# A change to a kernel

A Trainium2 kernel in raw Bass for eight cores. Each change is traced through the code before it is run; then its result is given, and at the end why.

## The inputs

From the reference program:

~~~python
D_MODEL = 1024
BATCH = 8
SEQ = 8192
DEPTH = 1
DEC_BATCH = 16
DEC_SEQ = 32
PAST_LEN = 4096
CHUNK = 64
N_META = 16
CONV_DIM = D_MODEL // 2
CONV_W = 3
N_HEADS = 8
N_KV_HEADS = 2
HEAD_DIM = 64
GROUP = N_HEADS // N_KV_HEADS
Q_DIM = N_HEADS * HEAD_DIM
KV_DIM = N_KV_HEADS * HEAD_DIM
MIX_DIM = CONV_DIM + Q_DIM
IN_DIM = 3 * CONV_DIM + Q_DIM + 2 * KV_DIM
WINDOW = 128
WIN_CHUNKS = WINDOW // CHUNK
N_BUCKETS = 32
MAX_DISTANCE = 128
D_FF = 4 * D_MODEL
EPS = 1e-6
SPLITS = [CONV_DIM, 2 * CONV_DIM, 3 * CONV_DIM, 3 * CONV_DIM + Q_DIM, 3 * CONV_DIM + Q_DIM + KV_DIM]
kernel_name = "hybrid_conv_swa_sink_stream_step"
def setup_inputs(seed: int = 0) -> dict:
    key = jax.random.key(seed)
    ks = jax.random.split(key, 20)
    n_win = min(WINDOW, PAST_LEN)
    f32 = jnp.float32
    nrm = lambda k, s, sc: jax.random.normal(k, s, f32) * sc
    gain = lambda k, s: 1.0 + 0.02 * jax.random.normal(k, s, f32)
    return {
        "x_prompt": nrm(ks[0], (BATCH, SEQ, D_MODEL), 1.0),
        "x_sample": nrm(ks[1], (DEC_BATCH, DEC_SEQ, D_MODEL), 1.0),
        "cache_k": nrm(ks[2], (DEPTH, DEC_BATCH, n_win, N_KV_HEADS, HEAD_DIM), 1.0),
        "cache_v": nrm(ks[3], (DEPTH, DEC_BATCH, n_win, N_KV_HEADS, HEAD_DIM), 1.0),
        "cache_meta_k": nrm(ks[4], (DEPTH, DEC_BATCH, N_META, N_KV_HEADS, HEAD_DIM), 1.0),
        "cache_meta_v": nrm(ks[5], (DEPTH, DEC_BATCH, N_META, N_KV_HEADS, HEAD_DIM), 1.0),
        "state_conv": nrm(ks[6], (DEPTH, DEC_BATCH, CONV_W - 1, CONV_DIM), 1.0),
        "meta_tokens": nrm(ks[7], (N_META, D_MODEL), 1.0),
        "norm_mix": gain(ks[8], (DEPTH, D_MODEL)),
        "w_in": nrm(ks[9], (DEPTH, D_MODEL, IN_DIM), D_MODEL ** -0.5),
        "conv_w": nrm(ks[10], (DEPTH, CONV_W, CONV_DIM), CONV_W ** -0.5),
        "attn_sinks": nrm(ks[11], (DEPTH, N_HEADS), 0.5),
        "rel_bias_table": nrm(ks[12], (N_BUCKETS, N_HEADS), 0.2),
        "norm_conv_out": gain(ks[13], (DEPTH, CONV_DIM)),
        "norm_attn_out": gain(ks[14], (DEPTH, Q_DIM)),
        "w_out": nrm(ks[15], (DEPTH, MIX_DIM, D_MODEL), MIX_DIM ** -0.5),
        "norm_mlp": gain(ks[16], (DEPTH, D_MODEL)),
        "w_up": nrm(ks[17], (DEPTH, D_MODEL, D_FF), D_MODEL ** -0.5),
        "w_down": nrm(ks[18], (DEPTH, D_FF, D_MODEL), D_FF ** -0.5),
        "norm_final": gain(ks[19], (D_MODEL,)),
    }
~~~

## The kernel

This version passes the check below. Parts that the changes do not touch are left out, as marked.

~~~python
import contextlib
import math
import numpy as np
import concourse.bass as bass
import concourse.mybir as mybir
from concourse.bass_utils import run_bass_kernel_spmd
F32 = mybir.dt.float32
BF16 = mybir.dt.bfloat16
AF = mybir.ActivationFunctionType
ALU = mybir.AluOpType
AX = mybir.AxisListType
D = 1024
# ... lines 13 to 16 left out
D_FF = 4096
# ... lines 18 to 22 left out
def _t5_bucket_np(rp):
    rp = np.asarray(rp, dtype=np.int32)
    nb = 16
    max_exact = 8
    ret = np.where(rp > 0, nb, 0)
    n = np.abs(rp)
    nf = np.maximum(n, 1).astype(np.float32)
    large = max_exact + (np.log(nf / np.float32(max_exact)) / np.float32(math.log(128 / max_exact))
                         * np.float32(nb - max_exact)).astype(np.int32)
    large = np.minimum(large, nb - 1)
    return ret + np.where(n < max_exact, n, large)
def _onehot_const():
    oh = np.zeros((32, GLEN + 1), np.float32)
    j = np.arange(GLEN)
    oh[_t5_bucket_np(j - 255), j] = 1.0
    return oh
def _mirror_const():
    m = np.zeros((128, 192), np.float32)
# ... lines 41 to 50 left out
class Signals:
    def __init__(self):
        self.at = {}
        self.n = {}
        self.sem = {}
    def did(self, kind, key=None, by=1):
        self.n[kind] = self.n.get(kind, 0) + by
        self.at[kind, key] = self.n[kind]
        return self.sem.get(kind), by
    def on(self, kind, key=None):
        return self.sem.get(kind), self.at.get((kind, key), 1)
class Plan:
    MM = 0.216
    def __init__(self, s_tok):
        self.NP = (s_tok - 512) // 512 + 2
        assert s_tok == 512 * (self.NP - 1) and self.NP >= 3
# ... lines 67 to 72 stand in the diff
        self.conv_done = set()
        self.lay()
        self.order = {e: [s[2] for s in sorted(v)] for e, v in self.steps.items()}
        self.xb_use = {}
        uses = [k for k in self.order["act"] if k[0] in ("A", "G", "J")]
        self.xb_use = {k: i for i, k in enumerate(uses)}
        self.xb_list = uses
    def tiles(self, p):
        return 3 if p == 0 else 2 if p == self.NP - 1 else 4
    def prompt_tiles(self, p):
        return 2 if p in (0, self.NP - 1) else 4
    def rows(self, p, s):
# ... lines 85 to 93 left out
    def kv_rows(self, p):
        if p == 0:
            return [("meta", 0, 16), ("s0", 272, 32), ("s1", 304, 32)]
        if p == self.NP - 1:
            return [("last", 128, 128)]
        return []
    def put(self, e, t, *label):
        self.steps[e].append((t, len(self.steps[e]), label))
    def later(self, t, dur, *label):
        self.timed.append((t, len(self.timed), dur, label))
        self.timed.sort()
    def pe(self, dur, label):
# ... lines 106 to 111 stand in the diff
            self.put("act", end + 0.1, *label)
            if kind == "kv":
                self.put("sp", end + 2.0, *label)
        elif kind == "c":
            self.put("act", end + 0.1, "cc", *key)
# ... lines 117 to 133 stand in the diff
            self.later(end + 1.5, 0.3, "Z", *key)
        elif kind == "Z":
            self.put("act", end + 0.1, "r2", *key)
            p, t = key
            for half in range(2):
                self.later(end + 1.5, 4 * self.MM, "OC", p, t, half)
                self.later(end + 1.5, 4 * self.MM, "OA", p, t, half)
        elif kind in ("OC", "OA"):
            self.put("dve", end + 0.1, "hc" if kind == "OC" else "ha", *key)
            if kind == "OA" and key[2] == 1:
                p, t, _ = key
                if p == 0 or p - 1 in self.up_done:
                    self.mlp_norm(end + 2.0, p, t)
                else:
                    self.held.append((p, t))
        elif kind == "up":
            self.put("act", end + 0.1, "ru", *key)
            self.put("dve", end + 0.8, "sq", *key)
            q, ph, f = key
            if ph == 1 and f == 15:
                self.up_done.add(q)
                for i, (p, t) in enumerate(self.held):
                    self.mlp_norm(end + 0.5 + 2 * i, p, t)
                self.held = []
            if f % 4 == 3:
                self.slot_free[16 * q + 8 * ph + f // 4] = end
        elif kind == "dn":
            self.put("dve", end + 0.1, "da", *key)
            q, ph, half, s = key
            if s == self.tiles(q) - 1:
                for part in range(2):
                    self.slot_free[16 * q + 8 * ph + 4 + 2 * half + part] = end
            if ph == 1 and half == 1:
                self.put("act", end + 1.5, "J", q, s)
                self.put("dve", end + 3.5, "J", q, s)
                self.put("pool", end + 5.2, "Y", q, s)
                if q + 2 < self.NP:
                    for r in ([s, 3] if (q, s) == (0, 2) else [s]):
                        if r < self.tiles(q + 2):
                            self.put("pool", end + 14.0, "X", q + 2, r)
    def mlp_norm(self, at, p, t):
        self.put("act", at, "G", p, t)
        self.put("dve", at + 1.9, "G", p, t)
        self.put("sp", at + 3.4, "G", p, t)
    def next_timed(self):
# ... lines 179 to 184 stand in the diff
            self.pe(dur, label)
    def mains(self, p):
        out = []
        if p < self.NP:
            w = 8 * self.MM * self.width(p) / 512
            out += [(w, ("K", p))] + [(w, ("q", p, j)) for j in range(4)] + [(w, ("V", p))]
            out += [(1.0, ("kv", p, i)) for i in range(len(self.kv_rows(p)))]
            for j in range(4):
                out += [(w, (what, p, j)) for what in ("c", "u", "b")]
        q = p - 1
        if q >= 0:
            w = 8 * self.MM * self.tokens(q) / 512
            for ph in range(2):
                out += [(w, ("up", q, ph, f)) for f in range(16)]
                out += [(16 * self.MM, ("dn", q, ph, half, s)) for half in range(2) for s in range(self.tiles(q))]
        return out
    def lay(self):
        for i, (s, _, _) in enumerate(self.norm_subs(0)):
            self.put("act", 5.0 + 4 * i, "A", 0, s)
            self.put("dve", 7.0 + 4 * i, "A", 0, s)
            self.put("sp", 8.5 + 4 * i, "A", 0, s)
        for p in range(self.NP + 1):
            begin = self.now
            mains = self.mains(p)
# ... lines 209 to 215 stand in the diff
                for i in range(n):
# ... lines 217 to 225 stand in the diff
                    if p >= 1:
                        self.put("pool", at - 13.0, "XS", p + 1, s)
                    self.put("act", at, "A", p + 1, s)
                    self.put("dve", at + 1.9, "A", p + 1, s)
                    self.put("sp", at + 3.4, "A", p + 1, s)
            for dur, label in mains:
                while self.timed and self.timed[0][0] <= self.now:
                    self.next_timed()
                self.pe(dur, label)
            while self.timed:
                self.now = max(self.now, self.timed[0][0])
                self.next_timed()
        for n in range(16 * self.NP):
            self.put("pool", 40.0 + n if n < 4 else self.slot_free[n - 4] + 0.2, "W", n)
def build(S_TOK):
    plan = Plan(S_TOK)
    NP = plan.NP
    nc = bass.Bass("TRN2", target_bir_lowering=False)
    G = Signals()
    did, on = G.did, G.on
    def din(name, shape, dt=F32):
        return nc.dram_tensor(name, list(shape), dt, kind="ExternalInput").ap()
    def dout(name, shape, dt=F32):
        return nc.dram_tensor(name, list(shape), dt, kind="ExternalOutput").ap()
    xp_d = din("xp", [S_TOK, D])
    xs_d = din("xs", [64, D])
    ck_d = din("ck", [128, 2, 128])
    cv_d = din("cv", [128, 2, 128])
    cmk_d = din("cmk", [16, 2, 128])
    cmv_d = din("cmv", [16, 2, 128])
    sconv_d = din("sconv", [128, 4, 2, 2])
    meta_d = din("meta", [16, D])
    gmix_d = din("gmix", [1, D])
    gmlp_d = din("gmlp", [1, D])
    gfin_d = din("gfin", [1, D])
    gcv_d = din("gcv", [128, 4])
    gatt_d = din("gatt", [128, 4])
    convw_d = din("convw", [128, 4, 3])
    sinks_d = din("sinks", [1, 8])
# ... lines 265 to 274 stand in the diff
    pv_d = dout("pv", [128, 128])
    pmk_d = dout("pmk", [16, 128])
    pmv_d = dout("pmv", [16, 128])
    pconv_d = dout("pconv", [128, 4, 2])
    sk_d = dout("sk", [64, 128])
    sv_d = dout("sv", [64, 128])
    sconvo_d = dout("sconvo", [128, 4, 2, 2])
    gscr = nc.dram_tensor("gscr", [8, GLEN + 1], BF16, kind="Internal").ap()
    w_s = nc.dram_tensor("w_s", [16, 128, 8, 512], BF16, kind="Internal").ap()
    with contextlib.ExitStack() as st:
        def sb(name, shape, dt):
            return st.enter_context(nc.sbuf_tensor("s_" + name, list(shape), dt))
        def ps(name, shape, dt):
            return st.enter_context(nc.psum_tensor("p_" + name, list(shape), dt))
        bank = [ps("bank%d" % i, [128, 512], F32) for i in range(4)]
# ... lines 290 to 292 left out
        WIN = sb("WIN", [128, 6, 8, 384], BF16)
        WOUT = sb("WOUT", [128, 8, D], BF16)
# ... lines 295 to 298 left out
        xh = [[sb("xh%d%d" % (p, s), [128, D], F32) for s in range(4)] for p in range(2)]
        gmix = sb("gmix", [128, D], F32)
        gmlp = sb("gmlp", [128, D], F32)
        gfin = sb("gfin", [128, D], F32)
        xb = [sb("xb%d" % i, [128, D], BF16) for i in range(2)]
        stage = sb("stage", [128, D], F32)
# ... lines 305 to 312 left out
        tmp = [sb("tmp%d" % i, [128, 512], F32) for i in range(2)]
# ... lines 314 to 317 left out
        ycsq = [sb("ycsq%d" % i, [128, 512], BF16) for i in range(2)]
        yaT = sb("yaT", [128, 4, 128], BF16)
        sq = sb("sq", [128, 4, 128], BF16)
        PP = [sb("PP%d" % i, [128, 2, 256], BF16) for i in range(2)]
        PT = [sb("PT%d" % i, [128, 4, 128], BF16) for i in range(3)]
# ... lines 323 to 344 left out
        kvst = {"meta": tmp[0][:, 0:256], "s0": rt[1][:, 0:256], "s1": rt[1][:, 256:512], "last": stage[:, 0:256]}
# ... lines 346 to 350 left out
        def col(kind, p, s, i):
            c = (("A", "G", "J").index(kind) * 8 + (p % 2) * 4 + s) * 3 + i
# ... lines 353 to 362 left out
        def pair_no(p, t, j):
            before = sum(plan.tiles(x) for x in range(p))
# ... lines 365 to 369 left out
        def up_no(q, ph, f):
            return q * 32 + ph * 16 + f
        ups = [(q, ph, f) for q in range(NP) for ph in range(2) for f in range(16)]
        convs = [(p, j) for p in range(NP) for j in range(4)]
# ... lines 374 to 391 left out
        def xb_before(label):
            n = plan.xb_use[label]
# ... lines 394 to 396 left out
            if kind == "J":
                return None
            return ("xt%d" % s if kind == "A" else "ht%d" % s), p
        def conv_parts(p, j):
            u = uc[j % 2]
            if p:
                T = plan.width(p)
                return [(slice(0, T), u[:, 2:2 + T], [u[:, i:i + T] for i in range(3)], slice(0, T), slice(0, T))]
            sam = u[:, 274:342].rearrange("p (a w) -> p a w", a=2)
            return [(slice(0, 272), u[:, 2:274], [u[:, 16 + i:272 + i] for i in range(3)], slice(16, 272), slice(0, 256)),
                    (slice(272, 336), sam[:, :, 2:34], [sam[:, :, i:i + 32] for i in range(3)], slice(272, 336),
                     slice(256, 320))]
        def shaped(ap, like):
            return ap.rearrange("p (a w) -> p a w", a=2) if len(like.shape) == 3 else ap
        bank_of = {}
        def pe_program(e):
# ... lines 413 to 415 left out
            def take(key, emptied):
# ... lines 417 to 420 left out
                bank_of[key] = r
                free[r] = emptied
                return bank[r]
            def wcols(bl):
                return bl // 3, (bl % 3) * 128
            def block(key, p, bl, emptied):
                W = plan.width(p)
                out = take(key, emptied)
                piece, c = wcols(bl)
                if p == 0:
                    e.wait_ge(*on("win%d" % piece))
                for k in range(8):
                    ins = e.matmul(out[:, 0:W], lhsT=WIN[:, piece, k, c:c + 128], rhs=xsT[:, k, 0:W], start=(k == 0),
                                   stop=(k == 7))
                ins.then_inc(*did("ip", key))
            def tables():
# ... lines 437 to 446 left out
            def K(p):
                for s, _, _ in plan.norm_subs(p):
# ... lines 449 to 452 left out
            def V(p):
                out = take(("V", p), ("vc", p))
                for t in range(plan.prompt_tiles(p)):
                    for k in range(8):
                        ins = e.matmul(out[:, t * 128:t * 128 + 128], lhsT=xsT[:, k, q0(p, t):q0(p, t) + 128],
                                       rhs=WIN[:, 0, k, 128:256], start=(k == 0), stop=(k == 7))
                ins.then_inc(*did("ip", ("V", p)))
            def kv(p, i):
                name, c0, n = plan.kv_rows(p)[i]
                out = take(("kv", name), ("kvc", name))
                for k in range(8):
                    ins = e.matmul(out[0:n, 0:256], lhsT=xsT[:, k, c0:c0 + n], rhs=WIN[:, 0, k, 0:256], start=(k == 0),
# ... lines 465 to 468 left out
            def u(p, j):
                block(("u", p, j), p, 7 + 3 * j, ("cu", (p, j)))
            def b(p, j):
                block(("b", p, j), p, 8 + 3 * j, ("yb", (p, j)))
            def zc(p, j):
                e.wait_ge(*on("ysq", (p, j)))
                if fetched:
                    e.wait_ge(*on(*fetched[-1]))
                for t in range(plan.tiles(p)):
                    n = plan.rows(p, t)
                    ins = e.matmul(zcol(p, t, 0)[0:n, :], lhsT=ycsq[j % 2][:, t * 128:t * 128 + n], rhs=ones[:],
                                   start=(j + t == 0), stop=(j == 3), skip_group_check=True)
                ins.then_inc(*did("zc", (p, j)))
            def S(p, t, j):
# ... lines 483 to 485 left out
                if n:
                    e.wait_ge(*on("nr", pairs[n - 1]))
# ... lines 488 to 507 left out
            def PV(p, t, j):
                n = pair_no(p, t, j)
                pt = PT[n % 3]
                if j == 0:
                    e.wait_ge(*on("vc", p))
                    if n:
                        e.wait_ge(*on("ya", tiles[tile_no(p, t) - 1]))
# ... lines 515 to 518 left out
                e.wait_ge(*on("pt%d" % (n % 3), n))
                for h in range(2):
                    rows, cols = slice(64 * h, 64 * h + 64), slice(64 * h, 64 * h + 64)
                    for w in range(2):
                        if (p, t) == (0, 2):
                            for s in range(2):
                                ins = e.matmul(OO[rows, j, 32 * s:32 * s + 32], lhsT=Vsm[:, s, w, cols],
                                               rhs=pt[:, 2 * h + w, 32 * s:32 * s + 32], start=(j + w + s == 0), stop=False,
                                               skip_group_check=True)
                        else:
                            ins = e.matmul(OO[rows, j, :], lhsT=VV[:, t + w, cols], rhs=pt[:, 2 * h + w, :],
                                           start=(j + w == 0), stop=False, skip_group_check=True)
                ins.then_inc(*did("pv", (p, t, j)))
            def M(p, t):
                n = tile_no(p, t)
                e.wait_ge(*on("pm%d" % (n % 2), n))
# ... lines 535 to 547 left out
            def Z(p, t):
# ... lines 549 to 553 left out
                for j in range(4):
                    ins = e.matmul(zcol(p, t, 1)[0:n, :], lhsT=sq[:, j, 0:n], rhs=ones[:], start=False, stop=(j == 3),
                                   skip_group_check=True)
                ins.then_inc(*did("za", (p, t)))
            def OC(p, t, half):
                n = plan.rows(p, t)
                e.wait_ge(*on("yct", (p, 3)))
                if p == 0:
                    e.wait_ge(*on("wout"))
                out = take(("OC", p, t, half), ("hc", (p, t, half)))
                for k in range(4):
                    ins = e.matmul(out[0:n, :], lhsT=ycT[:, k, t * 128:t * 128 + n],
                                   rhs=WOUT[:, k, half * 512:half * 512 + 512], start=(k == 0), stop=(k == 3))
                ins.then_inc(*did("op", ("C", p, t, half)))
            def OA(p, t, half):
                n = plan.rows(p, t)
                e.wait_ge(*on("ya", (p, t)))
                out = take(("OA", p, t, half), ("ha", (p, t, half)))
                for k in range(4):
                    ins = e.matmul(out[0:n, :], lhsT=yaT[:, k, 0:n], rhs=WOUT[:, 4 + k, half * 512:half * 512 + 512],
                                   start=(k == 0), stop=(k == 3))
                ins.then_inc(*did("op", ("A", p, t, half)))
            def up(q, ph, f):
                n = 16 * q + 8 * ph + f // 4
                T = plan.tokens(q)
                if ph == 0 and f == 0:
# ... lines 580 to 582 left out
                out = take(("up", q, ph, f), ("ru", (q, ph, f)))
                for k in range(8):
                    ins = e.matmul(out[:, 0:T], lhsT=ring[n % 4][:, k, (f % 4) * 128:(f % 4) * 128 + 128],
                                   rhs=h1nT[:, k, 0:T], start=(k == 0), stop=(k == 7))
                ins.then_inc(*did("up", (q, ph, f)))
            def dn(q, ph, half, s):
                n = 16 * q + 8 * ph + 4 + 2 * half
                m = plan.rows(q, s)
                out = take(("dn", q, ph, half, s), ("da", (q, ph, half, s)))
                e.wait_ge(*on("w%d" % (n % 4), n))
                for f in range(16):
                    if half == 0 and s == 0:
                        e.wait_ge(*on("sq", (q, ph, f)))
# ... lines 596 to 599 left out
                ins.then_inc(*did("dn", (q, ph, half, s)))
# ... lines 601 to 604 left out
            go = dict(T=tables, K=K, q=q, V=V, kv=kv, c=c, u=u, b=b, zc=zc, S=S, PV=PV, M=M, Z=Z, OC=OC, OA=OA, up=up, dn=dn)
            for step in plan.order["pe"]:
                go[step[0]](*step[1:])
        def act_program(e):
            def norm(kind, p, s, n, src):
# ... lines 610 to 614 left out
                e.activation(out=junk[0:n, :], in_=src, func=AF.Square, accum_out=col(kind, p, s, 0)[0:n, :]).then_inc(
                    *did("ns", key))
                e.wait_ge(*on("ns", key))
                e.activation(out=col(kind, p, s, 1)[0:n, :], in_=col(kind, p, s, 0)[0:n, :], func=AF.Ln, scale=1.0 / D,
# ... lines 619 to 622 left out
            def A(p, s):
                n = {a: c for a, _, c in plan.norm_subs(p)}[s]
                src, event = x_src(p, s)
                e.wait_ge(*on(*event))
                norm("A", p, s, n, src[0:n, :])
            def G_(p, s):
                n = plan.rows(p, s)
                e.wait_ge(*on("ha", (p, s, 1)))
                norm("G", p, s, n, xh[p % 2][s][0:n, :])
            def J(p, s):
                n = plan.rows(p, s)
                e.wait_ge(*on("da", (p, 1, 1, s)))
                norm("J", p, s, n, xh[p % 2][s][0:n, :])
            def K(p):
                src = bank[bank_of["K", p]]
                e.wait_ge(*on("ip", ("K", p)))
                if p == 0:
                    e.wait_ge(*on("zero"))
                    e.activation(out=KM[:, 0:16], in_=src[:, 0:16], func=AF.Copy)
                    e.activation(out=KTs[:, :, 128:160], in_=src[:, 272:336].rearrange("p (s c) -> p s c", s=2), func=AF.Copy)
                    e.activation(out=KT[:, 128:384], in_=src[:, 16:272], func=AF.Copy).then_inc(*did("kt", p))
# ... lines 644 to 646 left out
                T, Tb = plan.width(p), 128 * plan.prompt_tiles(p - 1)
                e.activation(out=KT[:, 0:128], in_=KT[:, Tb:Tb + 128], func=AF.Copy).then_inc(*did("kp", p))
                e.wait_ge(*on("kp", p))
                e.activation(out=KT[:, 128:128 + T], in_=src[:, 0:T], func=AF.Copy).then_inc(*did("kt", p))
            def q(p, j):
                W = plan.width(p)
# ... lines 653 to 655 left out
                e.activation(out=qT[:, j, 0:W], in_=bank[bank_of["q", p, j]][:, 0:W], func=AF.Copy, scale=0.125).then_inc(
                    *did("qc", (p, j)))
            def V(p):
# ... lines 659 to 668 left out
                e.activation(out=VV[:, 1:1 + n, :], in_=bank[bank_of["V", p]][:, 0:n * 128].rearrange(
                    "p (t c) -> p t c", t=n), func=AF.Copy).then_inc(*did("vc", p))
            def kv(p, i):
                name, _, n = plan.kv_rows(p)[i]
                src = bank[bank_of["kv", name]]
                e.wait_ge(*on("ip", ("kv", name)))
                if name == "meta":
                    e.wait_ge(*on("gv"))
                    e.activation(out=vmb[:], in_=src[0:16, 128:256], func=AF.Copy).then_inc(*did("vn", name))
                elif name != "last":
                    e.activation(out=Vsm[0:32, i - 1, 1, :], in_=src[0:32, 128:256], func=AF.Copy).then_inc(*did("vn", name))
                e.activation(out=kvst[name][0:n, :], in_=src[0:n, 0:256], func=AF.Copy).then_inc(*did("kvc", name))
            def cc(p, j):
                m = 4 * p + j
                src = bank[bank_of["c", p, j]]
                e.wait_ge(*on("ip", ("c", p, j)))
                if m >= 2:
                    e.wait_ge(*on("yb", convs[m - 2]))
                for cols, to, _, _, _ in conv_parts(p, j):
                    ins = e.activation(out=to, in_=shaped(src[:, cols], to), func=AF.Copy)
                ins.then_inc(*did("cc", (p, j)))
            def ct(p, j):
                e.wait_ge(*on("cu", (p, j)))
                e.wait_ge(*on("small"))
                for _, _, taps, _, res in conv_parts(p, j):
                    ins = e.activation(out=shaped(tmp[j % 2][:, res], taps[0]), in_=taps[0], func=AF.Copy,
                                       scale=convw[:, j, 0:1])
                ins.then_inc(*did("ct", (p, j)))
            def cy(p, j):
# ... lines 698 to 710 stand in the diff
                e.wait_ge(*on("mx", (p, t, j)))
                for h in range(2):
                    e.activation(out=SS[0:r, h, 0:KW], in_=SS[0:r, h, 0:KW], func=AF.Exp,
                                 bias=acol(n, 0, h)[0:r, :], accum_out=acol(n, 1, h)[0:r, :]).then_inc(
                                     *did("ex", (p, t, j, h)))
            def oq(p, t):
                n = plan.rows(p, t)
                m = tile_no(p, t)
                e.wait_ge(*on("ov", (p, t)))
                if m:
                    e.wait_ge(*on("za", tiles[m - 1]))
                e.activation(out=sq[:, :, 0:n], in_=OO[:, :, 0:n], func=AF.Square).then_inc(*did("osq", (p, t)))
            def r2(p, t):
                n = plan.rows(p, t)
                e.wait_ge(*on("za", (p, t)))
                e.wait_ge(*on("zc", (p, 3)))
                if p >= 2 and t < plan.tiles(p - 2):
                    e.wait_ge(*on("ha", (p - 2, t, 1)))
# ... lines 729 to 733 left out
            def ru(q, ph, f):
                n = up_no(q, ph, f)
                T = plan.tokens(q)
                e.wait_ge(*on("up", (q, ph, f)))
                if n >= 2:
                    e.wait_ge(*on("sq", ups[n - 2]))
# ... lines 740 to 743 left out
                e.activation(out=rt[n % 2][:, 0:T], in_=bank[bank_of["up", q, ph, f]][:, 0:T], func=AF.Relu).then_inc(
                    *did("ru", (q, ph, f)))
            go = dict(A=A, G=G_, J=J, K=K, q=q, V=V, kv=kv, cc=cc, ct=ct, cy=cy, ex=ex, oq=oq, r2=r2, ru=ru)
            for step in plan.order["act"]:
                go[step[0]](*step[1:])
        def dve_program(e):
# ... lines 750 to 761 left out
            def tables():
                for c in range(4):
                    e.wait_ge(*on("bm", c))
                    src = bank[bank_of["bias", c]][:].rearrange("p (h c) -> p h c", h=2)
                    e.tensor_copy(out=bias[:, 2 * c:2 * c + 2, 0:256], in_=src).then_inc(*did("bs", c))
                for c in range(4):
                    e.wait_ge(*on("bm", 4 + c))
                    src = bank[bank_of["biass", c]][0:64, :].rearrange("p (h c) -> p h c", h=2)
                    e.tensor_copy(out=BS[0:64, 2 * c:2 * c + 2, 0:256], in_=src).then_inc(*did("bs", 4 + c))
# ... lines 771 to 788 left out
            def norm(kind, p, s, n, src, gain, out, event):
                e.wait_ge(*on("rs", (kind, p, s)))
                e.scalar_tensor_tensor(out=out, in0=src, scalar=col(kind, p, s, 2)[0:n, :], in1=gain[0:n, :], op0=ALU.mult,
                                       op1=ALU.mult).then_inc(*did(event, (p, s)))
            def A(p, s):
                n = {a: c for a, _, c in plan.norm_subs(p)}[s]
                src, _ = x_src(p, s)
                norm("A", p, s, n, src[0:n, :], gmix, xb[plan.xb_use["A", p, s] % 2][0:n, :], "xn")
            def G_(p, s):
                n = plan.rows(p, s)
                norm("G", p, s, n, xh[p % 2][s][0:n, :], gmlp, xb[plan.xb_use["G", p, s] % 2][0:n, :], "hn")
            def J(p, s):
                n = plan.rows(p, s)
                xx = xh[p % 2][s][0:n, :]
                norm("J", p, s, n, xx, gfin, xx, "y")
            def cu(p, j):
                u = uc[j % 2]
                src = bank[bank_of["u", p, j]]
                parts = conv_parts(p, j)
# ... lines 808 to 813 left out
                    sam = u[:, 274:342].rearrange("p (a w) -> p a w", a=2)
                    e.tensor_copy(out=sam[:, :, 0:2], in_=sctx[:, j, :, :])
                e.wait_ge(*on("ip", ("u", p, j)))
                for cols, to, _, _, _ in parts:
                    ins = e.tensor_tensor(out=to, in0=shaped(src[:, cols], to), in1=to, op=ALU.mult)
                ins.then_inc(*did("cu", (p, j)))
                e.wait_ge(*on("cu", (p, j)))
                T = 272 if p == 0 else plan.width(p)
                if p == 0:
                    e.tensor_copy(out=sctxo[:, j, :, :], in_=sam[:, :, 32:34]).then_inc(*did("sctxo", j))
                e.tensor_copy(out=ctx[:, j, :], in_=u[:, T:T + 2]).then_inc(*did("ctx", (p, j)))
# ... lines 825 to 831 stand in the diff
                        o = shaped(t[:, res], taps[i])
# ... lines 833 to 839 stand in the diff
                ins.then_inc(*did("yb", (p, j)))
            def mx(p, t, j):
                n = pair_no(p, t, j)
                r = plan.rows(p, t)
                table_ = B0 if (p, t) == (0, 0) else BS if (p, t) == (0, 2) else bias
                for h in range(2):
                    e.wait_ge(*on("sc", (p, t, j, h)))
                e.tensor_tensor(out=SS[0:r, :, 0:KW], in0=SS[0:r, :, 0:KW], in1=table_[0:r, j:j + 5:4, 0:KW],
                                op=ALU.add).then_inc(*did("sb", n))
                e.wait_ge(*on("sb", n))
                e.tensor_reduce(out=acol(n, 0, 0, 2)[0:r, :], in_=SS[0:r, :, 0:KW], axis=AX.X, op=ALU.max,
                                negate=True).then_inc(*did("mx", (p, t, j)))
            def nr(p, t, j):
# ... lines 853 to 858 left out
                if n >= 2:
                    e.wait_ge(*on("pt%d" % ((n - 2) % 3), n - 2))
                if j == 0 and m >= 2:
                    e.wait_ge(*on("pm%d" % (m % 2), m - 2))
# ... lines 863 to 865 left out
                e.tensor_tensor(out=PP[n % 2][0:r, :, :], in0=SS[0:r, :, 0:256], in1=inv.to_broadcast([r, 2, 256]),
                                op=ALU.mult).then_inc(*did("nr", (p, t, j)))
            def ya(p, t):
# ... lines 869 to 871 left out
                if m:
                    e.wait_ge(*on("op", ("A",) + tiles[m - 1] + (1,)))
                g = gatt[:].rearrange("p (j o) -> p j o", o=1).to_broadcast([128, 4, n])
                e.tensor_tensor(out=yaT[:, :, 0:n], in0=OO[:, :, 0:n], in1=g, op=ALU.mult).then_inc(*did("ya", (p, t)))
            def hc(p, t, half):
                n = plan.rows(p, t)
                xx = xh[p % 2][t][0:n, half * 512:half * 512 + 512]
                e.wait_ge(*on("op", ("C", p, t, half)))
                e.wait_ge(*on("r2", (p, t)))
                e.wait_ge(*on(*x_event(p, t)))
                e.scalar_tensor_tensor(out=xx, in0=bank[bank_of["OC", p, t, half]][0:n, :], scalar=rcol(p, t, 2)[0:n, :],
                                       in1=xx, op0=ALU.mult, op1=ALU.add).then_inc(*did("hc", (p, t, half)))
            def ha(p, t, half):
                n = plan.rows(p, t)
                xx = xh[p % 2][t][0:n, half * 512:half * 512 + 512]
                e.wait_ge(*on("op", ("A", p, t, half)))
                e.wait_ge(*on("hc", (p, t, half)))
                e.scalar_tensor_tensor(out=xx, in0=bank[bank_of["OA", p, t, half]][0:n, :], scalar=rcol(p, t, 3)[0:n, :],
                                       in1=xx, op0=ALU.mult, op1=ALU.add).then_inc(*did("ha", (p, t, half)))
            def sq_(q, ph, f):
                n = up_no(q, ph, f)
                T = plan.tokens(q)
                r = rt[n % 2][:, 0:T]
                e.wait_ge(*on("ru", (q, ph, f)))
                if f == 0 and n:
                    b, bh = (q, 0) if ph else (q - 1, 1)
                    e.wait_ge(*on("dn", (b, bh, 1, plan.tiles(b) - 1)))
                e.tensor_tensor(out=hidT[:, f, 0:T], in0=r, in1=r, op=ALU.mult).then_inc(*did("sq", (q, ph, f)))
            def da(q, ph, half, s):
                n = plan.rows(q, s)
                xx = xh[q % 2][s][0:n, half * 512:half * 512 + 512]
                e.wait_ge(*on("dn", (q, ph, half, s)))
                if ph:
                    e.wait_ge(*on("da", (q, 0, half, s)))
                else:
                    e.wait_ge(*on("ha", (q, s, half)))
                e.tensor_tensor(out=xx, in0=bank[bank_of["dn", q, ph, half, s]][0:n, :], in1=xx, op=ALU.add).then_inc(
                    *did("da", (q, ph, half, s)))
            zeros()
# ... lines 911 to 937 stand in the diff
                    m = n - 4
                    q, mi = m // 16, m % 16
                    if mi % 8 < 4:
                        e.wait_ge(*on("up", (q, mi // 8, (mi % 8) * 4 + 3)))
                    else:
                        e.wait_ge(*on("dn", (q, mi // 8, (mi % 8 - 4) // 2, plan.tiles(q) - 1)))
                if n < 16:
                    e.wait_ge(*on("cs%d" % n))
                e.dma_start(out=ring[n % 4][:], in_=w_s[i]).then_inc(*did("w%d" % (n % 4), n, 16))
            def XS(p, s):
                n = plan.norm_subs(p)[s][2]
# ... lines 949 to 964 left out
            go = dict(W=W, XS=XS, X=X, Y=Y)
            for step in plan.order["pool"]:
                go[step[0]](*step[1:])
# ... lines 968 to 971 left out
        def sp_program(e):
            def init():
                e.dma_start(out=table[:], in_=table_d).then_inc(*did("table", None, 16))
                e.dma_start(out=ohs, in_=oh_d).then_inc(*did("oh", None, 16))
                for s in (3, 0, 1, 2):
                    n = {a: c for a, _, c in plan.norm_subs(0)}[s]
# ... lines 978 to 983 left out
                for to, src in ((convw, convw_d), (gcv, gcv_d), (gatt, gatt_d),
                                (sctx, sconv_d), (gmlp, gmlp_d.partition_broadcast(128)),
                                (gfin, gfin_d.partition_broadcast(128))):
                    e.dma_start(out=to[:], in_=src).then_inc(*did("small", None, 16))
            def tables():
# ... lines 989 to 1007 left out
            def kv(p, i):
                name, _, n = plan.kv_rows(p)[i]
# ... lines 1010 to 1020 left out
            def A(p, s):
# ... lines 1022 to 1025 left out
                e.dma_start_transpose(out=xsT[:, :, c0:c0 + n], in_=xb[plan.xb_use["A", p, s] % 2][0:n, :]).then_inc(
                    *did("xt%d" % s, p, 16))
            def G_(p, s):
# ... lines 1029 to 1032 left out
                e.dma_start_transpose(out=h1nT[:, :, s * 128:s * 128 + n],
                                      in_=xb[plan.xb_use["G", p, s] % 2][0:n, :]).then_inc(*did("ht%d" % s, p, 16))
            def pt(p, t, j):
                n = pair_no(p, t, j)
                r = plan.rows(p, t)
                e.wait_ge(*on("nr", (p, t, j)))
                if n >= 3:
                    e.wait_ge(*on("pv", pairs[n - 3]))
                e.dma_start_transpose(out=PT[n % 3][:, :, 0:r], in_=PP[n % 2][0:r].rearrange("p h c -> p (h c)")).then_inc(
                    *did("pt%d" % (n % 3), n, 16))
            def pm(p, t):
# ... lines 1044 to 1047 left out
                e.dma_start_transpose(out=PTm[m % 2][:, :, 0:r], in_=Pm[m % 2][0:r].rearrange("p h c -> p (h c)")).then_inc(
                    *did("pm%d" % (m % 2), m, 16))
            init()
            go = dict(A=A, G=G_, kv=kv, pt=pt, pm=pm)
            first = True
            for step in plan.order["sp"]:
                if first and not (step[0] == "A" and step[1] == 0):
                    tables()
                    cache()
                    first = False
                go[step[0]](*step[1:])
# ... lines 1059 to 1070 left out
        for kind in sorted(G.n):
            G.sem[kind] = st.enter_context(nc.semaphore("s_" + kind))
            G.n[kind] = 0
        block = st.enter_context(nc.Block())
        @block.tensor
        def _(e):
            pe_program(e)
        @block.scalar
        def _(e):
            act_program(e)
        @block.vector
        def _(e):
            dve_program(e)
        @block.gpsimd
        def _(e):
            pool_program(e)
        @block.sync
        def _(e):
# ... lines 1089 to 1095 left out
def kernel(x_prompt, x_sample, cache_k, cache_v, cache_meta_k, cache_meta_v, state_conv, meta_tokens,
           norm_mix, w_in, conv_w, attn_sinks, rel_bias_table, norm_conv_out, norm_attn_out, w_out,
           norm_mlp, w_up, w_down, norm_final):
    f = lambda a: np.ascontiguousarray(np.asarray(a, dtype=np.float32))
    x_prompt = f(x_prompt)
    x_sample = f(x_sample)
    B, S_TOK, _ = x_prompt.shape
    ncores = 8
    assert B == ncores
    nc = _get_nc(S_TOK)
    heads = [h for j in range(4) for h in (j, 4 + j)]
    qcols = np.concatenate([np.arange(64) + 64 * h for h in heads])
    w_in0 = f(w_in)[0]
# ... lines 1109 to 1119 stand in the diff
        "meta": f(meta_tokens), "gmix": f(norm_mix).reshape(1, D), "gmlp": f(norm_mlp).reshape(1, D),
# ... lines 1121 to 1127 stand in the diff
    cmk = f(cache_meta_k)[0].reshape(16, 16, 128)
    cmv = f(cache_meta_v)[0].reshape(16, 16, 128)
    sc = f(state_conv)[0]
    in_maps = []
    two = lambda a, c: np.ascontiguousarray(a[2 * c:2 * c + 2].transpose(1, 0, 2))
    for c in range(ncores):
        m = dict(common)
        m["xp"] = x_prompt[c]
        m["xs"] = np.ascontiguousarray(x_sample[2 * c:2 * c + 2].reshape(64, D))
        m["ck"] = two(ck, c)
        m["cv"] = two(cv, c)
        m["cmk"] = two(cmk, c)
        m["cmv"] = two(cmv, c)
        m["sconv"] = np.ascontiguousarray(sc[2 * c:2 * c + 2].reshape(2, 2, 4, 128).transpose(3, 2, 0, 1))
# ... lines 1142 to 1144 left out
    y_prompt = np.stack([R[c]["yp"] for c in range(ncores)]).astype(np.float32)
    y_sample = np.concatenate([R[c]["ys"].reshape(2, 32, D) for c in range(ncores)]).astype(np.float32)
    p_k = np.stack([R[c]["pk"].reshape(128, 2, 64) for c in range(ncores)])[None].astype(np.float32)
    p_v = np.stack([R[c]["pv"].reshape(128, 2, 64) for c in range(ncores)])[None].astype(np.float32)
    p_mk = np.stack([R[c]["pmk"].reshape(16, 2, 64) for c in range(ncores)])[None].astype(np.float32)
    p_mv = np.stack([R[c]["pmv"].reshape(16, 2, 64) for c in range(ncores)])[None].astype(np.float32)
    p_conv = np.stack([R[c]["pconv"].transpose(2, 1, 0).reshape(2, 512) for c in range(ncores)])[None].astype(np.float32)
    s_k = np.concatenate([R[c]["sk"].reshape(2, 32, 2, 64) for c in range(ncores)])[None].astype(np.float32)
    s_v = np.concatenate([R[c]["sv"].reshape(2, 32, 2, 64) for c in range(ncores)])[None].astype(np.float32)
    s_conv = np.concatenate([R[c]["sconvo"].transpose(2, 3, 1, 0).reshape(2, 2, 512) for c in range(ncores)])[None].astype(np.float32)
    return (y_prompt, y_sample, p_k, p_v, p_mk, p_mv, p_conv, s_k, s_v, s_conv)
~~~

## The check

Each version is built for the chip and then run in the instruction-level simulator with its race detector on. The run must end, and the outputs must be finite and agree with the reference within bounds. A version can fail by a data race, a semaphore race, a deadlock, NaN or inf, wrong values, a read of memory that it has not written, or a refusal by the build. The simulator fills memory that was never written with NaN and refuses most reads of bytes that still belong to an earlier tile.

## Change 1, to the kernel above

~~~diff
--- before.py
+++ after.py
@@ -67,6 +67,7 @@
         self.steps = {e: [] for e in ("pe", "act", "dve", "pool", "sp")}
         self.now = 25.0
         self.timed = []
+        self.scores = 0.0
         self.slot_free = {}
         self.up_done = set()
         self.held = []
@@ -106,6 +107,11 @@
         self.put("pe", self.now, *label)
         self.now += dur
         end, kind, key = self.now, label[0], label[1:]
+        if kind == "S":
+            self.scores = end
+            self.later(end + 16.3, 0.3, "PV", *key)
+            if key[2] == 3:
+                self.later(end + 17.3, 0.3, "M", *key[:2])
         if kind == "T":
             self.put("dve", end, "T")
         elif kind in ("K", "q", "V", "kv"):
@@ -117,17 +123,18 @@
         elif kind == "u":
             self.put("dve", end + 0.1, "cu", *key)
             self.put("act", end + 1.2, "ct", *key)
+            self.put("dve", end + 2.1, "c2", *key)
         elif kind == "b":
-            self.put("dve", end + 0.4, "c2", *key)
+            self.put("dve", end + 1.7, "c3", *key)
             self.put("act", end + 3.2, "cy", *key)
             self.later(end + 5.5, 0.3, "zc", *key)
         elif kind == "S":
             self.put("dve", end + 0.1, "mx", *key)
             self.put("act", end + 0.9, "ex", *key)
-            self.put("dve", end + 2.1, "nr", *key)
-            self.put("sp", end + 3.4, "pt", *key)
+            self.put("dve", end + 3.0, "nr", *key)
+            self.put("sp", end + 4.4, "pt", *key)
             if key[2] == 3:
-                self.put("sp", end + 3.5, "pm", *key[:2])
+                self.put("sp", end + 4.5, "pm", *key[:2])
         elif kind == "M":
             self.put("act", end + 0.1, "oq", *key)
             self.put("dve", end + 0.1, "ya", *key)
@@ -179,6 +186,10 @@
         at, _, dur, label = self.timed.pop(0)
         if label[0] == "Z" and label[1] not in self.conv_done:
             self.later(at + 2.0, dur, *label)
+        elif label[0] == "S" and self.now < self.scores + 4.3:
+            self.timed = [(max(a, self.scores + 4.3 + 0.1 * i) if k[0] == "S" else a, n, d, k)
+                          for i, (a, n, d, k) in enumerate([(at, _, dur, label)] + self.timed)]
+            self.timed.sort()
         else:
             if label[0] == "zc" and label[2] == 3:
                 self.conv_done.add(label[1])
@@ -209,7 +220,7 @@
             length = sum(m[0] for m in mains)
             if p < self.NP:
                 n = 4 * self.tiles(p)
-                first = begin + (sum(m[0] for m in mains[:6]) + 1.0 if p else length + 2.0)
+                first = begin + sum(m[0] for m in mains[:6]) + 1.0
                 gap = max(5.0, (begin + length + 10.0 - 32.0 - first) / n) if p else 5.5
                 if p == 0:
                     self.later(first - 0.1, 2.0, "T")
@@ -217,9 +228,6 @@
                     at = first + i * gap
                     t, j = divmod(i, 4)
                     self.later(at, 0.7, "S", p, t, j)
-                    self.later(at + 17.0, 0.3, "PV", p, t, j)
-                    if j == 3:
-                        self.later(at + 18.0, 0.3, "M", p, t)
             if p + 1 < self.NP:
                 for i, (s, _, _) in enumerate(self.norm_subs(p + 1)):
                     at = begin + (28.0 + 4 * i if p == 0 else 46.0 + 16 * i)
@@ -265,10 +273,10 @@
     table_d = din("table", [32, 8])
     oh_d = din("oh", [32, GLEN + 1])
     mir_d = din("mir", [128, 192])
-    win_d = din("win", [6, 128, 8, 384])
-    wout_d = din("wout", [128, 8, D])
-    wup_d = din("wup", [8, 128, 8, 512])
-    wdn_d = din("wdn", [8, 128, 8, 512])
+    win_d = din("win", [D, 2304])
+    wout_d = din("wout", [D, D])
+    wup_d = din("wup", [D, D_FF])
+    wdn_d = din("wdn", [D_FF, D])
     yp_d = dout("yp", [S_TOK, D])
     ys_d = dout("ys", [64, D])
     pk_d = dout("pk", [128, 128])
@@ -698,13 +706,13 @@
                 m = 4 * p + j
                 T = plan.tokens(p)
                 e.wait_ge(*on("yb", (p, j)))
+                if m >= 2:
+                    e.wait_ge(*on("zc", convs[m - 2]))
+                e.activation(out=ycsq[j % 2][:, 0:T], in_=tmp[j % 2][:, 0:T], func=AF.Square).then_inc(*did("ysq", (p, j)))
                 if p:
                     e.wait_ge(*on("op", ("C", p - 1, plan.tiles(p - 1) - 1, 1)))
                 e.activation(out=ycT[:, j, 0:T], in_=tmp[j % 2][:, 0:T], func=AF.Copy, scale=gcv[:, j:j + 1]).then_inc(
                     *did("yct", (p, j)))
-                if m >= 2:
-                    e.wait_ge(*on("zc", convs[m - 2]))
-                e.activation(out=ycsq[j % 2][:, 0:T], in_=tmp[j % 2][:, 0:T], func=AF.Square).then_inc(*did("ysq", (p, j)))
             def ex(p, t, j):
                 n = pair_no(p, t, j)
                 r = plan.rows(p, t)
@@ -825,7 +833,6 @@
             def c2(p, j):
                 parts = conv_parts(p, j)
                 t = tmp[j % 2]
-                src = bank[bank_of["b", p, j]]
                 e.wait_ge(*on("ct", (p, j)))
                 for i in (1, 2):
                     for _, _, taps, _, res in parts:
@@ -833,7 +840,13 @@
                         ins = e.scalar_tensor_tensor(out=o, in0=taps[i], scalar=convw[:, j, i:i + 1], in1=o, op0=ALU.mult,
                                                      op1=ALU.add)
                     ins.then_inc(*did("tap", (p, j, i)))
-                    e.wait_ge(*on("tap", (p, j, i)))
+                    if i == 1:
+                        e.wait_ge(*on("tap", (p, j, i)))
+            def c3(p, j):
+                parts = conv_parts(p, j)
+                t = tmp[j % 2]
+                src = bank[bank_of["b", p, j]]
+                e.wait_ge(*on("tap", (p, j, 2)))
                 e.wait_ge(*on("ip", ("b", p, j)))
                 for _, _, _, cols, res in parts:
                     ins = e.tensor_tensor(out=t[:, res], in0=src[:, cols], in1=t[:, res], op=ALU.mult)
@@ -911,27 +924,36 @@
             e.wait_ge(*on("gv"))
             e.tensor_copy(out=gvb, in_=bank[bank_of["gv"]][0:8, 0:GLEN + 1]).then_inc(*did("gvb"))
             e.wait_ge(*on("gmix"))
-            go = dict(A=A, G=G_, J=J, T=tables, cu=cu, c2=c2, mx=mx, nr=nr, ya=ya, hc=hc, ha=ha, sq=sq_, da=da)
+            go = dict(A=A, G=G_, J=J, T=tables, cu=cu, c2=c2, c3=c3, mx=mx, nr=nr, ya=ya, hc=hc, ha=ha, sq=sq_, da=da)
             for step in plan.order["dve"]:
                 go[step[0]](*step[1:])
         def pool_program(e):
             def init():
                 e.wait_ge(*on("oh"))
-                e.dma_start(out=WIN[:, 0], in_=win_d[0]).then_inc(*did("win0", None, 16))
+                def win(i):
+                    return win_d[:, 384 * i:384 * i + 384].rearrange("(k p) c -> p k c", p=128)
+                e.dma_start(out=WIN[:, 0], in_=win(0)).then_inc(*did("win0", None, 16))
                 e.dma_start(out=mir, in_=mir_d).then_inc(*did("mir", None, 16))
-                e.dma_start(out=WIN[:, 1], in_=win_d[1]).then_inc(*did("win1", None, 16))
+                e.dma_start(out=WIN[:, 1], in_=win(1)).then_inc(*did("win1", None, 16))
                 e.wait_ge(*on("zero"))
                 e.dma_start(out=kst, in_=ck_d).then_inc(*did("ck", None, 16))
                 e.dma_start(out=cmk, in_=cmk_d).then_inc(*did("cmk", None, 16))
                 e.dma_start(out=cmv[:], in_=cmv_d).then_inc(*did("cmv", None, 16))
                 e.dma_start(out=Vsm[:, :, 0, :], in_=cv_d).then_inc(*did("cv", None, 16))
                 for i in range(2, 6):
-                    e.dma_start(out=WIN[:, i], in_=win_d[i]).then_inc(*did("win%d" % i, None, 16))
-                e.dma_start(out=WOUT[:], in_=wout_d).then_inc(*did("wout", None, 16))
+                    e.dma_start(out=WIN[:, i], in_=win(i)).then_inc(*did("win%d" % i, None, 16))
+                for c in range(2):
+                    e.dma_start(out=WOUT[:, :, 512 * c:512 * c + 512], in_=wout_d[:, 512 * c:512 * c + 512].rearrange(
+                        "(k p) c -> p k c", p=128)).then_inc(*did("wout", None, 16))
                 for i in range(16):
                     ph, r = i // 8, i % 8
-                    src = wup_d[ph * 4 + r] if r < 4 else wdn_d[ph * 4 + r - 4]
-                    e.dma_start(out=w_s[i], in_=src).then_inc(*did("cs%d" % i, None, 16))
+                    if r < 4:
+                        src = wup_d[:, (ph * 4 + r) * 512:(ph * 4 + r) * 512 + 512]
+                    else:
+                        half, part = (r - 4) // 2, r % 2
+                        f0 = ph * 2048 + part * 1024
+                        src = wdn_d[f0:f0 + 1024, half * 512:half * 512 + 512]
+                    e.dma_start(out=w_s[i], in_=src.rearrange("(k p) c -> p k c", p=128)).then_inc(*did("cs%d" % i, None, 16))
             def W(n):
                 i = n % 16
                 if n >= 4:
@@ -1109,11 +1131,9 @@
     cols = [np.arange(2048, 2304), 1536 + qcols]
     for j in range(4):
         cols += [512 + 128 * j + np.arange(128), 1024 + 128 * j + np.arange(128), 128 * j + np.arange(128)]
-    win = w_in0[:, np.concatenate(cols)].reshape(8, 128, 6, 384).transpose(2, 1, 0, 3)
+    win = w_in0[:, np.concatenate(cols)]
     w_out0 = f(w_out)[0]
-    wout = w_out0[np.concatenate([np.arange(512), 512 + qcols])].reshape(8, 128, D).transpose(1, 0, 2)
-    wup = f(w_up)[0].reshape(8, 128, 8, 512).transpose(2, 1, 0, 3)
-    wdn = f(w_down)[0].reshape(2, 2, 8, 128, 2, 512).transpose(0, 4, 1, 3, 2, 5).reshape(8, 128, 8, 512)
+    wout = w_out0[np.concatenate([np.arange(512), 512 + qcols])]
     pk = lambda v: np.ascontiguousarray(v.reshape(-1, 128).T)
     convw = np.ascontiguousarray(f(conv_w)[0].reshape(3, 4, 128).transpose(2, 1, 0))
     common = {
@@ -1121,7 +1141,7 @@
         "gcv": pk(f(norm_conv_out)[0]), "gatt": pk(f(norm_attn_out)[0][qcols]),
         "gfin": f(norm_final).reshape(1, D), "convw": convw, "sinks": f(attn_sinks).reshape(1, 8),
         "table": f(rel_bias_table), "oh": _onehot_const(), "mir": _mirror_const(), "win": np.ascontiguousarray(win),
-        "wout": np.ascontiguousarray(wout), "wup": np.ascontiguousarray(wup), "wdn": np.ascontiguousarray(wdn),
+        "wout": np.ascontiguousarray(wout), "wup": f(w_up)[0], "wdn": f(w_down)[0],
     }
     ck = f(cache_k)[0].reshape(16, 128, 128)
     cv = f(cache_v)[0].reshape(16, 128, 128)
~~~

### Trace

1. Hunks in order.
- `self.scores` is added to the plan.
- `pe`: on "S", `PV` and `M` are queued from the real end of the score step.
- `u` now puts `c2` on DVE; `b` puts the new `c3` at +1.7; `nr`, `pt`, `pm` move to +3.0, +4.4, +4.5.
- `next_timed` postpones an S that is closer than 4.3 to the last one.
- `lay`: p=0 scores start after six mains instead of after all of them.
- `win`, `wout`, `wup`, `wdn` become plain 2-D DRAM tensors, with the blocking moved into the DMAs; `wout` is loaded in two.
- `cy`: `ysq` is issued before `yct`.
- DVE `c2` splits into `c2` and `c3` (`tmp`, `tap`, `yb`).
- The host stops blocking the weights.

2. Do the weight bytes land as before? Old win was `reshape(8,128,6,384).transpose(2,1,0,3)`, so [i,p,k,c] = w[128k+p, 384i+c]. The new `win_d[:, 384*i:...].rearrange("(k p) c -> p k c")` is the same. wout: row 128k+p, columns in halves of 512 covering 0–1023. wup: block `ph*4+r`, columns 512 wide, same. Old wdn unfolds rows to (ph, part, k, p) and is indexed ph*4+half*2+part. New r=6 gives half 1, part 0; r=7 gives half 1, part 1; `f0 = ph*2048 + part*1024`. They match; last block i=15: rows 3072–4095, columns 512–1023, in bounds.

3. Are these DMAs legal? They are issued from gpsimd, and the Trainium skill ties a casting DMA to that queue, so fp32 to BF16 holds. The SBUF side keeps partitions in dim 0; the k stepping falls on the DRAM side. Each DMA has 128·8 = 1024 runs, about 64 per engine. The skill warns of too many descriptors for the Pool carveout but gives no count that 64 per engine would exceed.

4. `wout` has two increments of 16. `did` ends with at["wout", None] = 32, and `G.n[kind] = 0` before emission shows counts come from an earlier pass, so the PE `on("wout")` asks for 32. Only the full total meets 32, so partial arrivals of two DMAs cannot pass it. `w_s` reads still wait `cs%d`.

5. Does the split of `c2` lose an order? `c2` waits `ct`, runs tap 1, waits for it, runs tap 2. `c3` opens with `e.wait_ge(*on("tap", (p, j, 2)))`, then `ip` of b, multiplies into `tmp`, and increments `yb`. `cc` still waits `yb` of m−2 before rewriting `uc`, and `yb` follows both taps. `bank_of["b",...]` is read only in `c3`. `c3` is in the DVE `go` table.

6. `cy` order: `ycsq` is rewritten after `zc` of m−2, a wait that moves with it. `yct` keeps its wait on the last OC of p−1. Both reads of `tmp` stay on ACT before `ct` of j+2: cy at b_end+3.2, that ct at b_end+5w+1.2, which is 5.5 for w=0.864. What was lost is only that zc(p) no longer follows that OC wait through `ysq`; yet `while self.timed:` drains every OC(p−1) onto PE before pass p, and zc neither reads nor writes `ycT`. r2(p−1) precedes cy(p,0) on ACT, and the `fetched` wait remains in zc (its contents are left out).

7. Can the postponement loop for ever or reorder? A popped S takes i=0, so it gets exactly `self.scores + 4.3`; the drain sets `now` to that value and `now <` the same value is false. The list is sorted, so later S entries get non-decreasing times. PV(j=3) at +16.3 precedes M at +17.3; S ends are at least 5.0 apart, so the next tile's PV falls after M.

8. Deadlock by order on the engines: S(n+1) waits `nr` n. nr sits at S_end+3.0 and S(n+1) starts at S_end+4.3 or later, so every DVE step ahead of nr comes from a PE step ahead of S(n+1). mx +0.1, ex +0.9, nr +3.0, pt +4.4 keep producer before consumer. pt(n) waits `pv` n−3: pt at least 15+4.4 after S_end(n−3), PV at 16.3 plus the steps that run ahead of it; nothing ahead of that PV needs an SP step behind pt(n). For `c3` at b_end+1.7 the bank of b is retaken three blocks later, 2.59 at the narrowest width. cc of j+2 comes at b_end+4w+0.1 = 3.56. Order holds.

9. p=0 by hand, w=1.134 from width 336. V ends at 31.80, kv0 at 32.80; T pops (due 32.70) and ends 34.80; S0 ends 35.50; kv1 36.50, kv2 37.50; c0 38.64. S1, due 38.30, goes to 39.80 and ends 41.61 after b0 (40.91). S2 ends 46.84, zc0 follows at 47.14. S3 ends 52.68, PV0 52.98, b3 54.11. SP's A(1,0) transpose, which overwrites `xsT`, is planned at 25+28+3.4 = 56.4, so b3 still comes first. M(0,0) lands near 70, after zc(0,3) near 60; an early Z would be held by the `conv_done` test. G(0,0) near 76 follows A(1,3) at 65, so `xb` uses stay in step.

10. T now precedes the p=0 convs. Its bank takes wait on V, q and `kvc` of meta; ACT's kv meta waits `gv`, which DVE also awaits before any step, so it is produced early. DVE's T at 34.80 precedes every cu. Scratch names (`ohs`, `kst`, `mir`, `gvb`) may alias work buffers; those lines are left out. T preceded S(0) before as well, and the convs have moved behind T, which gives T's operands no new earlier writer.

11. `kvst["meta"]` ends up as `rt[0]` (a left-out line rebinds it), rewritten by ru(0,0,0). That protection lies in lines left out (in `ru`), and the mutual order of kv(0,0) and ru(0,0,0) is unaltered by the move.

12. Weighing: no printed line leads to a fault. The riskiest new access is `c3` multiplying in place on `tmp`, closed by its wait on tap 2; the riskiest order is S against the later nr, closed by the 4.3 spacing. Remaining doubt lies in the left-out waits of S, Z and the p=0 tables. The forecast is that the version passes.

Verdict before the run: it passes the check (chance of passing: 77 in 100).

### Result

The version passed the check. It also gave the right result on a Trainium2 chip.

## Why change 1 passed

A near version deadlocked:

~~~text
DeadlockException: Deadlock detected!
simulate(): machine quiescent with 5 timeline(s) still parked — deadlock:
  Core 0: DVE waits for PE, PE waits for DVE.
  Core 0: DVE is stuck at I-26196 (EventSemaphore, just before kernel.py:858): s_sc (Sem178) is 34 and must be >= 35. PE I-928 (Matmult, kernel.py:512) would add 1, but comes 2 instructions after I-926, where PE is stuck; 485 more instructions would add to it.
  Core 0: PE is stuck at I-926 (EventSemaphore, just before kernel.py:511): s_nr (Sem159) is 17 and must be >= 22. DVE I-26213 (TensorTensor, kernel.py:877) would add 1, but comes 17 instructions after I-26196, where DVE is stuck; 242 more instructions would add to it.
[cut]
~~~

From that version to this one:

~~~diff
--- before.py
+++ after.py
@@ -110,4 +110,7 @@
         if kind == "S":
             self.scores = end
+            self.later(end + 16.3, 0.3, "PV", *key)
+            if key[2] == 3:
+                self.later(end + 17.3, 0.3, "M", *key[:2])
         if kind == "T":
             self.put("dve", end, "T")
@@ -123,5 +126,5 @@
             self.put("dve", end + 2.1, "c2", *key)
         elif kind == "b":
-            self.put("dve", end + 1.3, "c3", *key)
+            self.put("dve", end + 1.7, "c3", *key)
             self.put("act", end + 3.2, "cy", *key)
             self.later(end + 5.5, 0.3, "zc", *key)
@@ -129,5 +132,5 @@
             self.put("dve", end + 0.1, "mx", *key)
             self.put("act", end + 0.9, "ex", *key)
-            self.put("dve", end + 3.2, "nr", *key)
+            self.put("dve", end + 3.0, "nr", *key)
             self.put("sp", end + 4.4, "pt", *key)
             if key[2] == 3:
@@ -185,5 +188,7 @@
             self.later(at + 2.0, dur, *label)
         elif label[0] == "S" and self.now < self.scores + 4.3:
-            self.later(max(at, self.scores + 4.3), dur, *label)
+            self.timed = [(max(a, self.scores + 4.3 + 0.1 * i) if k[0] == "S" else a, n, d, k)
+                          for i, (a, n, d, k) in enumerate([(at, _, dur, label)] + self.timed)]
+            self.timed.sort()
         else:
             if label[0] == "zc" and label[2] == 3:
@@ -224,7 +229,4 @@
                     t, j = divmod(i, 4)
                     self.later(at, 0.7, "S", p, t, j)
-                    self.later(at + 17.0, 0.3, "PV", p, t, j)
-                    if j == 3:
-                        self.later(at + 18.0, 0.3, "M", p, t)
             if p + 1 < self.NP:
                 for i, (s, _, _) in enumerate(self.norm_subs(p + 1)):
~~~

PE `S` waits on the preceding pair's `nr`, so the postponed scores must stay in pair order on PE. That rule is in the code: `e.wait_ge(*on("nr", pairs[n - 1]))`.

`next_timed` keeps the order. When one S is too early, every queued S is raised with `max(a, self.scores + 4.3 + 0.1 * i)` over the sorted list, so none passes another. The popped S gets exactly `self.scores + 4.3` and is not postponed again at that time.

The near version moved only the popped S: `self.later(max(at, self.scores + 4.3), dur, *label)`. An S moved past the time of later ones could then be overtaken.

The message shows the result. With 17 pairs scored (`s_sc` 34, two per pair), the next S on PE waits at I-926 for `s_nr` 22 while it is 17. Counts follow issue order, so its predecessor's `nr` is 22nd on DVE, and that pair's S likely 22nd on PE. DVE at I-26196 needs `s_sc` 35, which I-928 would add, behind I-926; I-26213, the next of the five `nr` counts that PE still awaits, lies behind I-26196. Which pairs swapped is not printed.

The later `PV`/`M` timing keeps them behind a delayed S; that hunk alone was not run.

The trace in hindsight. The forecast was right. Step 7 decided it: "later S entries get non-decreasing times", with step 8 placing `nr` (+3.0) before the next S (+4.3).

One number in step 9 is false: "G(0,0) near 76". M ends at 70.28, Z at 72.08; the four OC/OA steps start at 73.58 and end at 77.03, so G is planned at 79.03. It still follows A(1,3) at 65. Step 8 also says too much with "every DVE step ahead of nr comes from a PE step": `lay` puts the A steps on DVE at planned times, with no PE step behind them.

Step 10 on T's bank waits and scratch aliases, step 11 on `rt[0]`, and the bank rotation in step 8 rested on left-out lines. The pass settles those doubts for the simulator, and the chip run gave the right result.

To carry over. Where a planner postpones one step of a chain whose steps wait on their predecessors, check that the other queued steps of the chain move with it, so that the emitted order on the in-order queue still matches the waits.
